# A change to a kernel

A Trainium2 kernel in raw Bass. Each change is traced through the code before it is run; then its result is given, and at the end why.

## The inputs

From the reference program:

~~~python
D_MODEL = 1024
BATCH = 1
SEQ = 256
DEPTH = 2
EPS = 1e-5
HEAD_DIM = 64
SSD_HEADS = 8
SSD_WIDTH = SSD_HEADS * HEAD_DIM
SSD_GROUPS = 2
SSD_STATE = 128
SSD_CHUNK = 128
CONV_K = 4
XBC_WIDTH = SSD_WIDTH + 2 * SSD_GROUPS * SSD_STATE
MOBA_HEADS = 4
MOBA_WIDTH = MOBA_HEADS * HEAD_DIM
MOBA_BLOCK = 256
MOBA_TOPK = 3
MOBA_QBLOCK = 64
SWA_HEADS = 4
SWA_KV_HEADS = 2
SWA_WIDTH = SWA_HEADS * HEAD_DIM
SWA_KV_WIDTH = SWA_KV_HEADS * HEAD_DIM
SWA_WINDOW = 128
SWA_BLOCK = 128
MIX_WIDTH = SSD_WIDTH + MOBA_WIDTH + SWA_WIDTH
N_IN = SSD_WIDTH + XBC_WIDTH + SSD_HEADS + 3 * MOBA_WIDTH + SWA_WIDTH + 2 * SWA_KV_WIDTH
PEER_HEADS = 8
PEER_TOPK = 16
PEER_NKEYS = 128
PEER_EXPERTS = PEER_NKEYS * PEER_NKEYS
PEER_DKEY = 256
PEER_HALF = PEER_DKEY // 2
PEER_CHUNK = 128
NSA_HEADS = 8
NSA_HEAD_DIM = 64
NSA_KV_HEADS = 2
NSA_GROUP = NSA_HEADS // NSA_KV_HEADS
NSA_WIDTH = NSA_HEADS * NSA_HEAD_DIM
KV_WIDTH = NSA_KV_HEADS * NSA_HEAD_DIM
CMP_LEN = 32
CMP_STRIDE = 16
def setup_inputs(seed=0):
    out = dict(first_inputs(seed))
    for name, value in second_inputs(seed + 1).items():
        if name != "x":
            out[name + "_2"] = value
    return out
def setup_inputs(seed=0):
    import zlib
    import numpy as np
    out = dict(_drawn_inputs(seed))
    spreads = {}
    factors = {'norm2_g': 2.884,
     'conv_b': 4.935,
     'ssd_norm_g': 3.953,
     'moba_norm_g': 4.514,
     'swa_sinks': 3.444,
     'swa_norm_g': 4.372,
     'ffn1_pre_g_2': 2.911,
     'ffn1_post_g_2': 3.714,
     'nsa_out_g_2': 3.427,
     'ret_gn_g_2': 6.096,
     'mix_post_g_2': 3.098,
     'xa_pre_g_2': 3.483,
     'xa_post_g_2': 3.343,
     'ffn2_pre_g_2': 5.3,
     'ffn2_post_g_2': 7.359}
    for name, (base, spread) in spreads.items():
        noise = np.random.default_rng([zlib.crc32(name.encode()), seed]).standard_normal(out[name].shape)
        drawn = base * np.exp(spread * noise) if base else spread * noise
        out[name] = __import__('jax').numpy.asarray(drawn.astype(out[name].dtype))
    for name, factor in factors.items():
        out[name] = (out[name] * factor).astype(out[name].dtype)
    return out
~~~

## The kernel

This version passes the check below. Parts that the changes do not touch are left out, as marked.

~~~python
from contextlib import ExitStack
import concourse.bass as bass
import numpy as np
from concourse import mybir
F32 = mybir.dt.float32
F32R = mybir.dt.float32r
BF16 = mybir.dt.bfloat16
U32 = mybir.dt.uint32
ALU = mybir.AluOpType
ACT = mybir.ActivationFunctionType
AX = mybir.AxisListType
P = 128
DEPTH = 2
D = 1024
T = 256
# ... lines 16 to 24 left out
HD = 64
# ... lines 26 to 32 left out
GROUPS = T // 8
# ... lines 34 to 36 left out
AHEAD = CHOOSE + GROUPS // 4 + 2
# ... lines 38 to 54 left out
C_ID, C_STRICT, C_KEEP, C_CAUS, C_BAND, C_IOTA, C_END = np.cumsum([0, 128, 128, 384, 256, 384, 128]).tolist()
# ... lines 56 to 74 left out
    def fill(self, name, n, bank=None, times=1, parts=0, of=None, last=None, start=0):
# ... lines 76 to 93 left out
def plan_first(before=None):
# ... lines 95 to 141 left out
    p.fill("eT", 2, bank=4)
    p.fill("G", 2, bank=6, times=GROUPS)
# ... lines 144 to 148 left out
    for n, (layer, t, u) in enumerate(expert_order()):
# ... lines 150 to 223 left out
def groups_behind(n):
    return range(max(2 * (n - LEAD) - 1, 0), max(min(2 * (n - LEAD) + 1, GROUPS), 0))
# ... lines 226 to 230 left out
class At:
# ... lines 232 to 235 left out
    def bank(self, name, i=0):
        return self.ps[:, self.plan.fills[name, i][0], :]
# ... lines 238 to 243 left out
    def filled(self, name, i=0, it=0):
        if (name, i) in self.plan.last_part:
            return self.part(self.plan, self.l, *self.plan.last_part[name, i]).done()
        b, _, n = self.plan.fills[name, i]
        return self.bf[b], self.l * self.plan.fill_count[b] + it + (self.plan.fill_base[b] + n + 1)
# ... lines 249 to 253 left out
    def empty_sem(self, name, i=0):
        return self.be[self.plan.fills[name, i][0]]
# ... lines 256 to 296 left out
def column(ap, n):
    a = ap.shape[1]
    return ap.rearrange("p (a o) -> p a o", o=1).broadcast_to([ap.shape[0], a, n])
def row(ap, n):
    a = ap.shape[1]
    return ap.rearrange("p (o a) -> p o a", o=1).broadcast_to([ap.shape[0], n, a])
def two_mixers_and_peer_then_nsa_retention_memory(nc, a, out, gates_dram, mem_dram, ada_dram):
    firsts = [plan_first()]
    firsts.append(plan_first(firsts[0]))
    second = plan_second(firsts[1])
    ctx = ExitStack()
    with ctx:
# ... lines 309 to 316 left out
        scr_at = -(-nc.sbuf_base // 32) * 32
        scr = sb("scr", 6144)
# ... lines 319 to 347 left out
        def S(name):
            if name not in signals:
                signals[name] = sem(name)
            return signals[name]
        def expert_part(l, it, n):
            return Part(it + (firsts[l].turn_base + firsts[l].turns - TURNS), n, piece_sems)
        def part(plan, l, name, i, after=0):
# ... lines 355 to 364 left out
        iota = cst[:, C_IOTA:C_IOTA + P]
        def view(buf, at_, n, pat=None, **kw):
            v = buf[:, at_:at_ + n]
            return v.rearrange(pat, **kw) if pat else v
# ... lines 369 to 380 left out
        xs = view(scr, 0, 1024, "p (a n) -> p a n", a=TT)
        xdt = view(scr, 1024, 1024, "p (a n) -> p a n", a=TT)
        Aseg = view(scr, 2048, 768, "p (b n) -> p b n", b=2)
        tmpA = view(work, 0, 1024, "p (b n) -> p b n", b=2)
        tmpX = view(scr, 2048, 2048, "p (a n) -> p a n", a=TT)
        final_g = view(scr, 4864, D)
        hT_all = hT[:, :, :].rearrange("p c t -> p (c t)")
        def ada_bias(c):
            b, at_ = (scr, 0) if c < 4 else (hT_all, 8)
            return b[0:1, (c - at_) * NBLK:(c - at_ + 1) * NBLK]
        late_acc = [view(mod, NBLK * c, NBLK) for c in ADA_BACK]
        def late_sub(s):
            j = s % LATE_BUFS
            return view(*(((scr, 3328), (scr, 3840), (scr, 4352), (scr, 4864), (scr, 5376), (work, 14888),
                           (work, 15400))[j]), NBLK)
        qT = view(work, 0, 4096, "p (c t) -> p c t", c=16)
        sc = view(work, 8192, 4096, "p (g n) -> p g n", g=32)
        sc2 = view(work, 12288, 4096, "p (g n) -> p g n", g=32)
        cand = view(work, 8192, 16 * PCOLS, "p (g n) -> p g n", g=16)
        sc_c = view(work, 12288, 16 * PCOLS, "p (g n) -> p g n", g=16)
        onehot = nc.alloc_sbuf_tensor_at("position_hot", [P, 256, PK], BF16, offset=work_at + 4 * 8192)
        keys = nc.alloc_sbuf_tensor_at("chosen_keys", [P, 16, 2, PK], BF16, offset=scr_at + 4 * 1024)
        V16 = view(scr, 0, 512, "p (g k) -> p g k", g=32)
        I16u = view(scr, 512, 512).bitcast(U32).rearrange("p (g k) -> p g k", g=32)
        Vc = view(scr, 1536, 256, "p (g k) -> p g k", g=16)
        Cu = view(scr, 1792, 256).bitcast(U32).rearrange("p (g k) -> p g k", g=16)
        Cd = view(scr, 3840, 1024).bitcast(U32).rearrange("p (g k) -> p g k", g=4)
        Cf = view(scr, 2048, 1024, "p (g k) -> p g k", g=4)
# ... lines 409 to 417 stand in the diff
        ada_row = [scr[0:1, c:c + NBLK // 2] for c in (512, 5888)]
        def ada_sub(s):
            return view(work, 14336 + NBLK * (s % 4), NBLK)
        gates_in = view(scr, 768, 4096, "p (b g i t) -> p b g i t", b=2, g=16, i=8)
        gact = [view(b, at_ + 1024 * j, 1024, "p (u c t) -> p u c t", u=2, c=2)
                for b, at_, n in ((mod, 2048, 3), (rowp, 0, 3), (work, 0, 14)) for j in range(n)]
        def parts_at(name, shape, at_):
            return nc.alloc_sbuf_tensor_at(name, shape, F32R, offset=at_)
        raw = ring[:, 0:2, :].rearrange("p s (r n) -> p (s r) n", r=2)
        upper = parts_at("weights_upper", [P, 2, PART], ring_at + 4 * 2 * TILE)
        lower = parts_at("weights_lower", [P, 2, PART], ring_at + 4 * 3 * TILE)
        step = (hT_at - mod_at) // (4 * T)
        hT1_span = parts_at("hT1_span", [P, step + KC, T], mod_at)
        hT_up = hT1_span[:, step:step + KC, :]
        hT1 = hT_up, hT1_span[:, 0:KC, :]
        hT1_both = [hT1_span[:, c:c + step + 1:step, :] for c in range(KC)]
# ... lines 434 to 448 left out
        sgate = view(scr, 2048, 1024, "p (b n) -> p b n", b=2)
        sup = view(scr, 3072, 1024, "p (b n) -> p b n", b=2)
# ... lines 451 to 458 left out
        near = [view(b, at_ + 384 * j, 384) for b, at_, n in ((h_all, 0, 5), (work, 9648, 3)) for j in range(n)]
        sel = [view(b, at_ + 384 * j, 384) for b, at_, n in
               ((work, 10800, 3), (work, 1024, 2), (scr, 3072, 2), (work, 14336, 1)) for j in range(n)]
        ro = view(work, 3072, 1024, "p (a n) -> p a n", a=TT)
        Zsum = view(scr, 2048, 960, "p (s j n) -> p s j n", s=2, j=JP)
        retm = view(work, 14832, RH * 384, "p (h n) -> p h n", h=RH)
        memnT = view(scr, 0, 2048, "p (c t) -> p c t", c=KC)
        tmpB = view(scr, 2048, 1024, "p (b n) -> p b n", b=2)
        onsa = view(mod, 0, 1024, "p (a n) -> p a n", a=TT)
        hidc = view(scr, 4096, 512)
        hidcT = view(scr, 4608, 128)
        hidrep = view(scr, 4736, 512, "p (k g n) -> p k g n", k=2, g=2)
        kcT = view(scr, 5248, 32)
        vcbd = view(scr, 5280, 512, "p (g r d) -> p g r d", g=2, r=4)
        cS = view(scr, 5792, 240)
        cPad = view(mod, R2["end"] + 484, 512)
        cPT = view(scr, 4096, 512)
# ... lines 476 to 481 left out
        rS = [view(b, at_ + 384 * j, 384) for b, at_ in ((mod, 0), (scr, 2048)) for j in range(2)]
# ... lines 483 to 493 left out
        def _(sp):
# ... lines 495 to 522 left out
            for l in range(DEPTH):
# ... lines 524 to 530 left out
                def spill(n):
                    for j in range(2):
                        sp.wait_ge(*k.emptied("G", j, 2 * n + 1))
                    sp.dma_start(gates_dram[n], gates_out[n % 2]).then_inc(gates_spilled[n % 2], 16)
                def fetch(n):
                    if n < 2:
                        for b in range(2):
                            sp.wait_ge(gates_spilled[b], l * (16 * GROUPS // 4) + (16 * GROUPS // 4 + 16))
                    else:
                        sp.wait_ge(S("gated"), l * (2 * TURNS) + 4 * (n - 1))
# ... lines 541 to 560 left out
                for n, (layer, t, u) in enumerate(expert_order()):
# ... lines 562 to 571 left out
                    if 0 <= n - LEAD - RAW - 1 < GROUPS // 2:
                        spill(n - LEAD - RAW - 1)
                    if n == LEAD + RAW + GROUPS // 2 + 1:
# ... lines 575 to 582 left out
            for l in range(DEPTH):
                load_raw(second, l, a["parts2"])
# ... lines 585 to 590 left out
        def _(g):
# ... lines 592 to 605 left out
            for l in range(DEPTH):
                g.wait_ge(*part(firsts[l], 0, "wq", 7).lower())
                for n in range(POOLED):
# ... lines 609 to 611 left out
                    g.tensor_tensor(lower[:, p_.r % SPLIT, :], raw[:, p_.r, :],
                                    upper[:, p_.r % SPLIT, :].bitcast(F32), ALU.subtract).then_inc(lower_ready, 1)
        @block.tensor
        def _(pe):
# ... lines 616 to 725 left out
            def by_token_halves(p_, banks, cols, src, chunks, lo_up, signal):
# ... lines 727 to 730 left out
                for t in range(TT):
                    for n in range(2):
                        for j, c in enumerate(chunks):
# ... lines 734 to 737 left out
                    for j, c in enumerate(chunks):
# ... lines 739 to 817 left out
            for l in range(DEPTH):
# ... lines 819 to 826 left out
                for i, c_ in enumerate(ADA_FRONT if l == 0 else ()):
# ... lines 828 to 830 left out
                    for c in range(ADA_DVE, KC):
                        mm(k.bank("ada", i), cT[:, c:c + 1].broadcast_to([P, P]), w[:, c, :], start=(c == ADA_DVE),
# ... lines 833 to 953 left out
                def first_layer(n, t, u):
# ... lines 955 to 957 left out
                    else:
                        second = ("Ux1", t) if u else ("Ux0", 0, t - AHEAD)
                        pe.wait_ge(*k.free(*second))
                        doubled(expert_part(l, 0, n), (k.bank("U", u), k.bank(*second[:2])), hT1, hT1_both)
                def ada_rows(n):
                    for tile in range(ADA_TILES if l + 1 < DEPTH else 0):
                        if ada_sub_step(KC * tile + KC - 1) + 2 == n:
                            pe.wait_ge(*k.free("row", tile))
                            pe.wait_ge(S("ada_used"), KC * tile + KC)
                            mm(k.bank("row", tile)[0:1, :], ones[:, 0:1], ada_acc[tile % 2], start=True, stop=True,
                               skip_group_check=True).then_inc(k.fill_sem("row", tile), 1)
                order = expert_order()
                for n in range(LEAD):
                    first_layer(n, *order[n][1:])
                pe.wait_ge(S("chosen"), l + 1)
                for i in range(2):
                    pe.wait_ge(*k.free("eT", i))
                    for j in range(4 - 2 * i):
                        m = nc.tensor.transpose(k.bank("eT", i)[:, j * P:(j + 1) * P],
# ... lines 977 to 988 stand in the diff
                    for i in groups_behind(n):
                        gate_group(i)
                for i in range(4):
                    pe.wait_ge(*k.free("acc", i))
                    mm(k.bank("acc", i), zeros, cst[:, 0:NBLK], start=True, stop=False, skip_group_check=True)
                def last_piece(up, lo):
                    for t_ in range(TT):
                        for src, w in ((hid_lo, up), (hid_up, up), (hid_up, lo)):
                            for c in range(2):
                                for dh in range(2):
                                    m = mm(k.bank("acc", 2 * t_ + dh), src[:, 1, c, t_ * P:(t_ + 1) * P],
                                           w[:, c, dh * NBLK:(dh + 1) * NBLK], start=False, stop=False,
                                           skip_group_check=True)
                            if t_ == TT - 1 and src is hid_up and w is up:
                                m.then_inc(upper_used, 1)
                        if t_ == TT - 1:
# ... lines 1005 to 1008 left out
                def second_layer(n, t, u):
# ... lines 1010 to 1020 left out
                    pe.wait_ge(S("gated"), l * (2 * TURNS) + t * 2 + (u + 1))
# ... lines 1022 to 1034 left out
            for l in range(DEPTH):
                k = at(second, l)
# ... lines 1037 to 1102 left out
                for i in range(4):
                    s = i // 2
                    p_ = part(second, l, "cw1", i)
# ... lines 1106 to 1221 left out
        def _(act):
# ... lines 1223 to 1234 left out
            def take(k, name, i, dst, func=ACT.Copy, src=None, **kw):
                act.wait_ge(*k.filled(name, i))
                f(dst, k.bank(name, i) if src is None else src, func, **kw).then_inc(k.empty_sem(name, i), 1)
# ... lines 1238 to 1254 left out
            def upper_tokens(k, name, signal, banks=range(4), to=hT_up):
                for i in banks:
                    act.wait_ge(*k.filled(name, i))
# ... lines 1258 to 1260 left out
            act.dma_start(scr[0:1, 0:4 * NBLK], a["ada_b"][0:1, 0:4 * NBLK]).then_inc(S("mod_bias"), 16)
# ... lines 1262 to 1266 left out
            def row1_in(l, c0=0):
                act.dma_start(rowp[:, c0:], a["row1"][l:l + 1, c0:].broadcast_to([P, R1["end"] - c0]))\
# ... lines 1269 to 1271 left out
            def mod_back(c0, c1):
                for b in range(2):
                    act.wait_ge(ada_kept[b], 16 * (c1 * D // NBLK))
                act.dma_start(mod[:, c0 * D:c1 * D], ada_dram[0:1, c0 * D:c1 * D].broadcast_to([P, (c1 - c0) * D]))\
                    .then_inc(S("mod_in"), 16)
            act.dma_start(rowp[:, 0:D], a["row1"][0:1, 0:D].broadcast_to([P, D])).then_inc(S("n1_in"), 16)
# ... lines 1278 to 1285 left out
            for l in range(DEPTH):
# ... lines 1287 to 1290 left out
                for i, c_ in enumerate(ADA_FRONT if l == 0 else ()):
                    if i == len(ADA_FRONT) - 1:
                        upper_tokens(k, "hT", "upper1", (0, 1))
                    take(k, "ada", i, mod[:, c_ * NBLK:(c_ + 1) * NBLK])
# ... lines 1295 to 1297 left out
                def late_take(*tiles):
                    for j in tiles if l == 0 else ():
                        c = ADA_BACK[j]
                        take(k, "late", j, mod[:, c * NBLK:(c + 1) * NBLK])
# ... lines 1302 to 1315 left out
                for i in range(4):
                    if i:
                        ahead("xbc", i)
                    take(k, "xbc", i, xpad[:, 2 * i:2 * i + 2, 3:259])
# ... lines 1320 to 1339 left out
                take(k, "mq", 0, mqk[:, 0:2, :], scale=HD ** -0.5)
                take(k, "mq", 1, mqk[:, 2:4, :])
                late_take(0, 1)
                if l == 0:
                    for i in range(4):
                        take(k, "mT", i, mem_t[:, 2 * i:2 * i + 2, :])
# ... lines 1346 to 1350 left out
                def decays(i):
                    for j in (i, i + 1):
                        take(k, "seg", j, Ldec[:, j, :], ACT.Exp, src=k.bank("seg", j)[:, 0:384])
                decays(0)
                ahead("sq", 0)
                take(k, "sq", 0, sqk[:, 0:2, :], scale=HD ** -0.5)
                decays(2)
                ahead("sq", 1)
                take(k, "sq", 1, sqk[:, 2:4, :])
# ... lines 1360 to 1364 left out
                for t in range(TT):
                    take(k, "z", t, zs[:, t, :], ACT.Silu)
                for i in range(ATT_H):
                    take(k, "mPT", i, mP[:, i, :], src=k.bank("mPT", i)[:, 0:384])
                decays(6)
                for i in range(ATT_H):
                    take(k, "sPT", i, sP[:, i, :], src=k.bank("sPT", i)[:, 0:384])
# ... lines 1372 to 1384 left out
                for i in range(8):
                    ahead("wq", i)
                    for e in range(2):
                        act.wait_ge(*k.filled("wq", 2 * i + e))
# ... lines 1389 to 1393 left out
                for i in range(8):
                    g_ = 16 * (i % 2) + 4 * (i // 2)
                    take(k, "s", i, sc[:, g_:g_ + 4, :])
                late_take(4, 5)
                def gelu(n, t, u):
                    act.wait_ge(*expert_part(l, 0, n).done())
                    if t >= AHEAD:
                        act.wait_ge(S("gated"), l * (2 * TURNS) + (2 * (t - AHEAD) + 2))
                    mine = gact[t % AHEAD][:, u, :, :]
                    if t < AHEAD or l == 0:
                        f(mine, k.bank("U", u), ACT.Gelu).then_inc(k.empty_sem("U", u), 1)
# ... lines 1405 to 1413 left out
                def gates(i):
                    n = i // 2
                    act.wait_ge(gates_spilled[n % 2], l * (16 * GROUPS // 4) + (16 * (n // 2) + 16))
                    for j in range(2):
                        act.wait_ge(*k.filled("G", j, i))
                        f(gates_out[n % 2][:, :, 8 * (i % 2) + 4 * j:8 * (i % 2) + 4 * j + 4],
                          k.bank("G", j).rearrange("p (t i) -> p i t", t=4), ACT.Copy)\
                            .then_inc(k.empty_sem("G", j), 1)
                def ada_take(tile):
                    act.wait_ge(*k.filled("row", tile))
# ... lines 1424 to 1428 left out
                    m.then_inc(k.empty_sem("row", tile), 1)
                for n, (layer, t, u) in enumerate(expert_order()):
# ... lines 1431 to 1434 left out
                    if l + 1 < DEPTH:
# ... lines 1436 to 1440 left out
                        if n == 112:
                            act.wait_ge(S("gated"), 2 * (AHEAD + 3))
                            mod_back(2, 5)
                        if n == 118:
                            act.wait_ge(S("gated"), 2 * (AHEAD + 6))
# ... lines 1446 to 1455 left out
                    if n == 2 * AHEAD:
# ... lines 1457 to 1459 left out
                        else:
                            act.dma_start(final_g, a["final_g"].rearrange("(o n) -> o n", o=1).broadcast_to([P, D]))\
# ... lines 1462 to 1473 left out
            act.wait_ge(S("gated"), DEPTH * 2 * TURNS)
            def rows(l, name, n, signal):
                act.dma_start(mod[:, R2[name]:R2[name] + n],
                              a["row2"][bass.ds(l, 1), R2[name]:R2[name] + n].broadcast_to([P, n]))\
                    .then_inc(S(signal), 16)
            upper_part(part(second, 0, "f1gu", 0))
# ... lines 1480 to 1489 left out
            for t in range(TT):
# ... lines 1491 to 1493 left out
                if t == 0:
                    upper_part(part(second, 0, "f1gu", 1))
# ... lines 1496 to 1499 left out
            for l in range(DEPTH):
                k = at(second, l)
                def upper_gains(name, g0):
                    for i in range(4):
                        act.wait_ge(*k.filled(name, i))
# ... lines 1505 to 1509 left out
                def ahead(name, first_, n=1):
                    parts_ahead(second, l, name, first_, n)
                def first_halves_of(name, dst, i, signal, **kw):
                    for e in range(2):
                        act.wait_ge(*k.filled(name, 2 * i + e))
                        act.sem_inc(S("held"), 1)
                        m = f(dst[:, 2 * i + e, :], k.bank(name, 2 * i + e)[:, 0:T], ACT.Copy, **kw)
                    m.then_inc(S(signal), 1)
                def after(n, name, i, factor):
# ... lines 1519 to 1523 left out
                    else:
                        act.wait_ge(*k.filled(name, i))
# ... lines 1526 to 1530 left out
                def ffn(name, n):
# ... lines 1532 to 1543 left out
                    for i in range(0, FC, 2):
                        j = i // 2
                        past = n // 3 * (FC // 2) + j
                        def first_halves(dst, part_):
                            for e in range(2):
                                act.wait_ge(*k.filled(name + "gu", 2 * part_ + e))
                                act.sem_inc(S("held"), 1)
                                m = f(dst[:, e * T:(e + 1) * T], k.bank(name + "gu", 2 * part_ + e)[:, 0:T], ACT.Copy)
# ... lines 1552 to 1566 left out
                    if name == "f2" and l + 1 < DEPTH:
                        upper_part(part(second, l + 1, "f1gu", 0))
# ... lines 1569 to 1572 left out
                    elif l + 1 < DEPTH:
                        upper_part(part(second, l + 1, "f1gu", 1))
# ... lines 1575 to 1578 left out
                for i in range(2):
                    ahead("nin", i)
                    take(k, "nin", i, qn[:, 2 * i:2 * i + 2, :], scale=HD ** -0.5)
                ahead("nin", 2, 2)
                for i in range(4, 6):
                    c = 2 * (i % 2)
                    ahead("nin", i)
                    take(k, "nin", i, kk[:, c:c + 2, :])
                ahead("nsv", 0, 2)
                for t in range(TT):
                    act.wait_ge(*k.filled("nsv", t))
                    act.sem_inc(S("held"), 1)
                    f(stat(152 + 24 * t, 24), k.bank("nsv", t)[:, 256:280], ACT.Sigmoid)
                for t in range(TT):
                    f(vt2[:, t, 0:256], k.bank("nsv", t)[:, 0:256], ACT.Copy).then_inc(k.empty_sem("nsv", t), 1)
                softmax_exp(near, NSA_H, 40, 56, "wmax", l + 1, "wexp")
                for i in range(2):
                    ahead("ret", i)
                    take(k, "ret", i, qr[:, 2 * i:2 * i + 2, :])
                softmax_exp(sel, NSA_H, 88, 104, "lmax", l + 1, "lexp")
                for i in range(2):
                    ahead("ret", 2 + i)
                    take(k, "ret", 2 + i, kr[:, 2 * i:2 * i + 2, :])
                ahead("rv", 0, 2)
                for i in range(NSA_H):
                    take(k, "wPT", i, near[i], src=k.bank("wPT", i)[:, 0:384])
                ahead("cw1", 0, 4)
                act.wait_ge(*k.filled("hid"))
                f(hidc[0:30, :], k.bank("hid")[0:30, :], ACT.Silu).then_inc(k.empty_sem("hid"), 1)
                for i in range(NSA_H):
                    take(k, "lPT", i, sel[i], src=k.bank("lPT", i)[:, 0:384])
# ... lines 1610 to 1613 left out
                act.wait_ge(*k.filled("lO", 1))
# ... lines 1615 to 1619 left out
                for t in range(TT):
                    take(k, "rg", t, gr[:, t, :], ACT.Silu)
# ... lines 1622 to 1643 left out
                for i in range(4):
                    if i % 2 == 0:
                        ahead("xv", i, 2)
                    take(k, "xv", i, vx[:, i % 2, (i // 2) * NBLK:(i // 2 + 1) * NBLK])
# ... lines 1648 to 1652 left out
                for i in range(XH):
# ... lines 1654 to 1658 left out
                    m.then_inc(k.empty_sem("xS", i), 1)
                for i in range(XH):
                    take(k, "xPT", i, PTx[:, i, :])
# ... lines 1662 to 1675 left out
        def _(v):
            def mean_squares(parts, n):
                for j, (src, junk) in enumerate(parts):
# ... lines 1679 to 1686 left out
            def take(k, name, i, dst, src=None, scale=1.0):
                v.wait_ge(*k.filled(name, i))
                v.tensor_scalar(dst, k.bank(name, i) if src is None else src, scale, None, ALU.mult)\
                    .then_inc(k.empty_sem(name, i), 1)
            def masked_max(k, name, i, bias, dst, heads, top):
                v.wait_ge(*k.filled(name, i))
                v.sem_inc(S("held"), 1)
                for t in range(TT):
                    c = slice(0, P) if t == 0 else slice(P, 3 * P)
                    j = top + t * heads + i
                    m = v.tensor_tensor_reduce(out=dst[:, c], in0=k.bank(name, i)[:, c], in1=bias[:, c],
                                               scale=1.0, scalar=LOWEST, op0=ALU.add, op1=ALU.max,
                                               accum_out=st[:, j:j + 1])
                m.then_inc(k.empty_sem(name, i), 1)
            def lower_part(p_):
# ... lines 1702 to 1704 left out
                v.tensor_tensor(lower[:, s, :], raw[:, p_.r, :], upper[:, s, :].bitcast(F32), ALU.subtract)\
# ... lines 1706 to 1710 left out
            def lower_tokens(k, name, lower_, signal, before, banks=range(4), upper_=hT_up):
                for n, i in enumerate(banks):
                    v.wait_ge(S(signal), before + (n + 1))
                    v.tensor_tensor(lower_[:, 2 * i:2 * i + 2, :].rearrange("p c t -> p (c t)"), k.bank(name, i),
                                    upper_[:, 2 * i:2 * i + 2, :].bitcast(F32).rearrange("p c t -> p (c t)"),
                                    ALU.subtract).then_inc(k.empty_sem(name, i), 1)
# ... lines 1717 to 1722 left out
            for l in range(DEPTH):
# ... lines 1724 to 1745 left out
                for i, c_ in enumerate(ADA_FRONT if l == 0 else ()):
# ... lines 1747 to 1809 left out
                for tap in range(1, 4):
# ... lines 1811 to 1818 left out
                    if tap == 1:
                        ahead("wint", 0)
                        ahead("wint", 1)
                        for t in range(TT):
                            take(k, "wint", t, vt[:, t, :], src=k.bank("wint", t)[:, 0:392])
# ... lines 1824 to 1830 left out
                    elif tap == 2:
# ... lines 1832 to 1834 left out
                        v.tensor_scalar(eq, y, 1.0, None, ALU.is_equal)
# ... lines 1836 to 1854 left out
                def seg_in(i):
                    if i >= 2:
                        v.wait_ge(*k.filled("seg", i - 2))
# ... lines 1858 to 1882 left out
                for t in range(TT):
                    v.wait_ge(*k.filled("xs", t))
                    v.tensor_tensor(xdt[:, t, :].rearrange("p (h d) -> p h d", d=HD),
                                    k.bank("xs", t).rearrange("p (h d) -> p h d", d=HD),
                                    column(stat(136 + 8 * t, 8), HD), ALU.mult)
                    v.tensor_tensor(xs[:, t, :].rearrange("p (h d) -> p h d", d=HD),
                                    k.bank("xs", t).rearrange("p (h d) -> p h d", d=HD),
                                    column(rowp[:, R1["dsk"]:R1["dsk"] + 8], HD), ALU.mult)\
                        .then_inc(k.empty_sem("xs", t), 1)
                for g_ in range(2):
                    v.wait_ge(*k.filled("cb", g_))
                    v.tensor_tensor(cbm[:, g_, :], k.bank("cb", g_)[:, 0:384], keep, ALU.mult)\
                        .then_inc(k.empty_sem("cb", g_), 1)
# ... lines 1896 to 1901 left out
                v.tensor_tensor(halves(224, 4), sink, halves(200, 4), ALU.subtract)
# ... lines 1903 to 1922 left out
                for name, c0, rc in (("mO", 512, 232), ("sO", 768, 240)):
                    v.wait_ge(*k.filled(name))
                    for t in range(TT):
                        m = v.tensor_tensor(h[:, t, c0:c0 + 256].rearrange("p (h d) -> p h d", d=HD),
                                            k.bank(name)[:, t * T:(t + 1) * T].rearrange("p (h d) -> p h d", d=HD),
                                            column(stat(rc + 4 * t, 4), HD), ALU.mult)
                    m.then_inc(k.empty_sem(name), 1)
                v.drain()
                parts = [(t, c0, 256, g0) for c0, g0 in ((512, R1["moba"]), (768, R1["swa"])) for t in range(TT)]
                mean_squares([(h[:, t, c0:c0 + n], tmpA[:, j // 2, (j % 2) * n:(j % 2 + 1) * n])
                              for j, (t, c0, n, _) in enumerate(parts)], [256] * 4)
                rstd("one", 2 * l + 1, EPS1)
                for j, (t, c0, n, g0) in enumerate(parts):
# ... lines 1936 to 1938 left out
                for t in range(TT):
                    v.wait_ge(*k.filled("y", t))
                    v.tensor_tensor(h[:, t, 0:SSD_W], k.bank("y", t), xs[:, t, :], ALU.add)\
                        .then_inc(k.empty_sem("y", t), 1)
# ... lines 1943 to 1964 left out
                for nb in range(2):
                    c = slice(nb * NBLK, (nb + 1) * NBLK)
                    for t in range(TT):
                        if nb == 1 and t == 0:
                            v.wait_ge(S("early1"), l + 1)
                        else:
                            v.wait_ge(*k.filled("wout", 2 * nb + t))
                        v.tensor_tensor(tmpA[:, t, :], k.bank("wout", 2 * nb + t), mod[:, 2 * D:3 * D][:, c], ALU.mult)\
                            .then_inc(k.empty_sem("wout", 2 * nb + t), 1)
# ... lines 1974 to 1985 left out
                for i in range(8):
# ... lines 1987 to 1990 left out
                    for e in range(2):
                        v.tensor_tensor(qT[:, 2 * i + e, :], k.bank("wq", 2 * i + e)[:, T:2 * T], qT[:, 2 * i + e, :],
                                        ALU.add).then_inc(k.empty_sem("wq", 2 * i + e), 1)
# ... lines 1994 to 2016 left out
                for a0, a1, n, at_ in ((0, PROWS, PK, 0), (PROWS, PK, 4, PROWS * PK)):
                    shape = [P, 16, a1 - a0, n]
                    v.tensor_tensor(cand[:, :, at_:at_ + (a1 - a0) * n].rearrange("p g (a b) -> p g a b", b=n),
                                    pair[:, :, 0, a0:a1].rearrange("p g (a o) -> p g a o", o=1).broadcast_to(shape),
                                    pair[:, :, 1, 0:n].rearrange("p g (o b) -> p g o b", o=1).broadcast_to(shape),
# ... lines 2022 to 2025 left out
                v.tensor_tensor(gate, Vc[:, :, :], Vc[:, :, 0:1].broadcast_to([P, 16, PK]), ALU.subtract)\
# ... lines 2027 to 2029 left out
                for j, (op, n) in enumerate(((ALU.logical_shift_right, 4), (ALU.bitwise_and, 15),
# ... lines 2031 to 2038 left out
                v.scalar_tensor_tensor(out=Cf[:, 2, :], in0=Cf[:, 2, :], scalar=float(PROWS - PROWS * PK // 4),
                                       in1=Cf[:, 0, :], op0=ALU.add, op1=ALU.subtract)
                v.tensor_tensor(Cf[:, 3, :], Cf[:, 3, :], Cf[:, 1, :], ALU.subtract)
# ... lines 2042 to 2045 left out
                for e in range(2):
                    n = POOLED + 1 + 4 * e
                    v.drain()
                    v.tensor_tensor(onehot[:, :, :], column(Cf[:, e, :], PK), row(iota[:, 0:PK], 256), ALU.is_equal)
                    lower_part(expert_part(l, 0, n))
                    v.drain()
                    o = onehot[:, :, :].rearrange("p (g k) j -> p g k j", g=16)
                    v.tensor_tensor(o, o, keys[:, :, e, :].rearrange("p g (o j) -> p g o j", o=1)
                                    .broadcast_to([P, 16, PK, PK]), ALU.mult)
                    lower_part(expert_part(l, 0, n + 1))
                    v.drain()
                    v.tensor_reduce(E3[:, e, :], onehot[:, :, :], AX.X, ALU.add)
                    for i in range(n + 2, n + 4 - e):
                        lower_part(expert_part(l, 0, i))
                v.wait_ge(S("gexp"), l + 1)
                v.tensor_reduce(stat(248, 16), gate, AX.X, ALU.add)
                v.drain()
                v.reciprocal(stat(248, 16), stat(248, 16))
                v.drain()
# ... lines 2065 to 2083 stand in the diff
                    if t < AHEAD or l == 0:
                        v.wait_ge(*k.emptied("U", u, t))
                    else:
                        v.wait_ge(S("gelu"), 2 * (t - AHEAD) + u + 1)
                    i0 = 4 * (t % 2) + 2 * u
                    def tokens(ap):
                        return ap.rearrange("p c (g t) -> p c g t", t=16)
                    g_ = gates_in[:, t // 2 % 2, :, i0:i0 + 2, :].rearrange("p g c t -> p c g t")
                    act_ = tokens(gact[t % AHEAD][:, u, :, :])
                    v.tensor_tensor(tokens(hid_up[:, u, :, :]), act_, g_, ALU.mult)
                    v.tensor_tensor(act_, act_, g_, ALU.mult)
                    v.drain()
                    v.tensor_tensor(hid_lo[:, u, :, :], gact[t % AHEAD][:, u, :, :], hid_up[:, u, :, :].bitcast(F32),
                                    ALU.subtract).then_inc(S("gated"), 1)
                def ada_piece(s):
                    tile, i = divmod(s, KC)
                    acc = ada_acc[tile % 2]
                    if i == 0:
                        if tile >= 2:
                            v.wait_ge(*k.filled("row", tile - 2))
                        v.wait_ge(S("ada_bias_in"), 16 * tile + 16)
                        v.sem_inc(S("held"), 1)
                    v.wait_ge(ada_landed[s % 4], 16 * (s // 4) + 16)
                    v.drain()
                    v.scalar_tensor_tensor(out=acc, in0=ada_sub(s), scalar=cT[:, i:i + 1],
                                           in1=acc if i else ada_bias_row, op0=ALU.mult, op1=ALU.add)\
                        .then_inc(S("ada_used"), 1)
                def halves_added(t, u):
                    v.wait_ge(S("hidden_first"), 2 * (t - AHEAD) + u + 1)
                    mine = gact[t % AHEAD][:, u, :, :]
                    second = ("Ux1", t) if u else ("Ux0", 0)
                    v.tensor_tensor(mine[:, 0, :], k.bank("U", u)[:, T:2 * T], mine[:, 0, :], ALU.add)\
                        .then_inc(k.empty_sem("U", u), 1)
# ... lines 2117 to 2123 stand in the diff
                        continue
                    if layer == 1 and t + 1 < TURNS:
                        v.wait_ge(*expert_part(l, 0, n).done())
                        gate_hidden(t + 1, u)
                    if n + SPLIT < EXPERTS:
                        lower_part(expert_part(l, 0, n + SPLIT))
                    elif l + 1 < DEPTH and n + 1 < EXPERTS:
                        lower_part(part(firsts[l + 1], 0, "xbc", n + SPLIT - EXPERTS))
# ... lines 2132 to 2138 stand in the diff
                        for s in range(ADA_SUBS):
                            if ada_sub_step(s) == n:
                                ada_piece(s)
                        if n == 122:
                            v.wait_ge(S("mod_in"), 32)
                            v.wait_ge(S("par1_in"), 32)
                            v.sem_inc(S("held"), 1)
                            v.scalar_tensor_tensor(out=mod[:, D:2 * D], in0=mod[:, D:2 * D], scalar=1.0,
                                                   in1=rowp[:, R1["n1"]:R1["n1"] + D], op0=ALU.add, op1=ALU.mult)
                    if n == 2 * AHEAD - 2:
                        gate_hidden(0, 0)
                        gate_hidden(0, 1)
                if l:
                    lower_part(part(second, 0, "f1gu", 0))
                    v.wait_ge(S("mod_in"), 48)
                for t in range(TT):
                    for nb in range(2):
                        i = 2 * t + nb
                        v.wait_ge(*k.filled("acc", i))
                        v.tensor_tensor(tmpX[:, t, nb * NBLK:(nb + 1) * NBLK], k.bank("acc", i),
                                        mod[:, 5 * D + nb * NBLK:5 * D + (nb + 1) * NBLK], ALU.mult)\
                            .then_inc(k.empty_sem("acc", i), 1)
# ... lines 2161 to 2170 left out
            for l in range(DEPTH):
                k = at(second, l)
                def ahead(name, first_, n=1):
                    parts_ahead(second, l, name, first_, n)
                def lower_next(name, i):
                    lower_part(part(second, l, name, i))
# ... lines 2177 to 2183 left out
                def gained(n, name, g0, nb, tokens=range(TT)):
                    c = slice(nb * NBLK, (nb + 1) * NBLK)
                    for t in tokens:
# ... lines 2187 to 2189 left out
                        if nb == 0:
                            m.then_inc(k.empty_sem(name, t), 1)
# ... lines 2192 to 2201 left out
                def post_norm(n, name, g0, next_part=None):
                    for t in range(TT):
                        gained(n, name, g0, 1, (t,))
                        reciprocal_of(t, 4 * n + 3 + t).then_inc(k.empty_sem(name, 2 + t), 1)
# ... lines 2206 to 2218 left out
                def second_halves(name, dst, i, signal, scale=1.0):
                    v.wait_ge(S(signal), l * 4 + (i + 1))
                    v.sem_inc(S("held"), 1)
                    for e in range(2):
                        d_ = dst[:, 2 * i + e, :]
                        v.scalar_tensor_tensor(out=d_, in0=k.bank(name, 2 * i + e)[:, T:2 * T], scalar=scale, in1=d_,
                                               op0=ALU.mult, op1=ALU.add).then_inc(k.empty_sem(name, 2 * i + e), 1)
                def gains(name, g0, value):
                    for i in range(4):
                        v.wait_ge(S("upper_gain"), value + (i + 1))
                        v.sem_inc(S("held"), 1)
                        for c in (2 * i, 2 * i + 1):
                            m = v.scalar_tensor_tensor(out=hT2[1][:, c, :],
# ... lines 2232 to 2234 left out
                                                       op1=ALU.subtract)
                        m.then_inc(k.empty_sem(name, i), 1)
                def ffn(name, n):
# ... lines 2238 to 2250 left out
                    def halves_added(dst, i):
                        for e in range(2):
# ... lines 2253 to 2255 left out
                            d_ = dst[:, e * T:(e + 1) * T]
                            v.tensor_tensor(d_, k.bank(name + "gu", 2 * i + e)[:, T:2 * T], d_, ALU.add)\
                                .then_inc(k.empty_sem(name + "gu", 2 * i + e), 1)
                    for i in range(0, FC, 2):
# ... lines 2260 to 2262 left out
                        if i == 0:
                            v.wait_ge(*k.filled(name + "R"))
                            v.tensor_copy(rstd_row, k.bank(name + "R")[:, 0:T]).then_inc(k.empty_sem(name + "R"), 1)
# ... lines 2266 to 2277 left out
                        v.tensor_tensor(hid2[1][:, i:i + 2, :].rearrange("p c t -> p (c t)"), gate_,
                                        hid2[0][:, i:i + 2, :].bitcast(F32).rearrange("p c t -> p (c t)"),
                                        ALU.subtract).then_inc(S("hidden"), 1)
# ... lines 2281 to 2296 left out
                for s in range(2):
                    i = 2 + s
                    ahead("nin", i)
                    v.wait_ge(*k.filled("nin", i))
                    b = k.bank("nin", i).rearrange("p (g t) -> p g t", g=2)
                    v.tensor_copy(Z[0:HD, 2 * s:2 * s + 2, :], b[0:HD])
                    v.tensor_copy(Z[HD:P, 2 * s:2 * s + 2, 0:T - 1], b[HD:P, :, 1:T]).then_inc(k.empty_sem("nin", i), 1)
# ... lines 2304 to 2317 left out
                v.tensor_tensor(Zp2[1][:, :, :, :], Zsum, Zp2[0][:, :, :, :].bitcast(F32), ALU.subtract)\
                    .then_inc(S("zp"), 1)
                def maxima(name, dst, top, signal):
                    for i in range(NSA_H):
                        masked_max(k, name, i, alibi[:, i, :], dst[i], NSA_H, top)
# ... lines 2323 to 2332 left out
                def combine(name, br):
                    for t in range(TT):
                        v.wait_ge(*k.filled(name, t))
                        src = k.bank(name, t).rearrange("p (h d) -> p h d", d=HD)
                        fa = column(fac[:, br, t * NSA_H:(t + 1) * NSA_H], HD)
                        if br == 2:
                            dst = onsa[:, t, :].rearrange("p (h d) -> p h d", d=HD)
                            v.tensor_tensor(dst, src, fa, ALU.mult).then_inc(k.empty_sem(name, t), 1)
                        else:
                            v.tensor_tensor(tmpB[:, t, :].rearrange("p (h d) -> p h d", d=HD), src, fa, ALU.mult)\
                                .then_inc(k.empty_sem(name, t), 1)
# ... lines 2344 to 2350 left out
                for i in range(RH):
                    v.wait_ge(*k.filled("rS", i))
                    v.tensor_tensor(rS[i], k.bank("rS", i)[:, 0:384], retm[:, i, :], ALU.mult)\
                        .then_inc(k.empty_sem("rS", i), 1)
                ahead("rv", 0, 2)
                for t in range(TT):
                    take(k, "rv", t, vr[:, t, :])
# ... lines 2358 to 2361 left out
                for t in range(TT):
                    v.wait_ge(*k.filled("rO", t))
                    v.tensor_copy(ro[:, t, :], k.bank("rO", t)).then_inc(k.empty_sem("rO", t), 1)
# ... lines 2365 to 2371 left out
                for t in range(TT):
                    v.tensor_tensor(roh[t], roh[t], column(stat(248 + 4 * t, 4), P), ALU.subtract)
# ... lines 2374 to 2388 left out
                v.wait_ge(*k.filled("hidT"))
# ... lines 2390 to 2395 left out
                m.then_inc(k.empty_sem("hidT"), 1)
                v.wait_ge(*k.filled("kc"))
# ... lines 2398 to 2402 left out
                m.then_inc(k.empty_sem("kc"), 1)
                ahead("rg", 0)
                v.wait_ge(S("ret_rstd"), l + 1)
                for t in range(TT):
                    v.tensor_tensor(roh[t], roh[t], column(stat(264 + 4 * t, 4), P), ALU.mult)
# ... lines 2408 to 2413 left out
                for c in range(KC):
                    m = v.scalar_tensor_tensor(out=memT2[1][:, c, :], in0=memnT[:, c, :],
                                               scalar=colp[:, K2["mem"] + c:K2["mem"] + c + 1],
                                               in1=memT2[0][:, c, :].bitcast(F32), op0=ALU.mult, op1=ALU.subtract)
# ... lines 2418 to 2422 left out
                v.wait_ge(*k.filled("cS"))
                v.tensor_tensor(cS, k.bank("cS")[:, 0:240], cb3, ALU.add).then_inc(k.empty_sem("cS"), 1)
# ... lines 2425 to 2427 left out
                v.tensor_tensor(c3, c3, column(stat(120, 16), NCMP), ALU.subtract).then_inc(S("cmax"), 1)
# ... lines 2429 to 2440 left out
                v.tensor_tensor(cPad.rearrange("p (r n) -> p r n", n=32)[:, :, 0:NCMP], c3,
                                column(stat(136, 16), NCMP), ALU.mult).then_inc(S("cprob"), 1)
                v.wait_ge(*k.filled("cPT"))
                v.tensor_copy(cPT[:, :], k.bank("cPT")).then_inc(k.empty_sem("cPT"), 1)
# ... lines 2445 to 2470 left out
                for i in range(XH):
                    v.wait_ge(*k.filled("xS", i))
# ... lines 2473 to 2529 left out
def weight_tiles(w, rows=D):
    kk, n = w.shape
# ... lines 2532 to 2537 left out
def t_tiles(w):
    kk, n = w.shape
# ... lines 2540 to 2545 left out
def kernel(**inputs):
# ... lines 2547 to 2594 left out
    aps = {n: nc.dram_tensor("in_" + n, v.shape, F32, kind="ExternalInput").ap() for n, v in arrays.items()}
# ... lines 2596 to 2602 left out
~~~

## The check

Each version is built for the chip and then run in the instruction-level simulator with its race detector on. The run must end, and the outputs must be finite and agree with the reference within bounds. A version can fail by a data race, a semaphore race, a deadlock, NaN or inf, wrong values, a read of memory that it has not written, or a refusal by the build. The simulator fills memory that was never written with NaN and refuses most reads of bytes that still belong to an earlier tile. The race detector takes semaphore waits and drains, with what follows from them, as order. Queue order serves between TensorE's matmuls and transposes, except in the row-tile case below; on another engine it does not order a compute instruction's write after an earlier compute instruction's read, whatever the distance. It also counts as data races, when nothing orders them, two engines on one PSUM bank and 32-partition quadrant, reads included; two matmuls from different row tiles of one tiling mode into one bank and quadrant; and two Pool instructions in which different Q7 cores both read or both write the same 16 partitions, the cores being counted from each operand's start partition. A wait on an engine's compute instruction covers its earlier compute instructions. Most reads of SBUF or PSUM bytes last written under another tensor's name are refused, padding included.

## Change 1, to the kernel above

~~~diff
--- before.py
+++ after.py
@@ -409,9 +409,14 @@
         far = view(scr, 4864, 256)
         E3 = view(scr, 3072, 768, "p (a t) -> p a t", a=3)
         gate = E3[:, 2, :].rearrange("p (g k) -> p g k", k=PK)
-        ET = view(scr, 0, 768, "p (a t) -> p a t", a=3)
-        hotA = view(scr, 768, 2048, "p (b t i) -> p b t i", b=2, t=8)
-        hotB = view(scr, 2816, 2048, "p (b t i) -> p b t i", b=2, t=8)
+        def halves_at(name, shape, at_):
+            return nc.alloc_sbuf_tensor_at(name, shape, BF16, offset=scr_at + 4 * at_)
+        place2 = halves_at("places_twice", [P, GROUPS, 2, 8, 2], 0)
+        iota16 = halves_at("iota_halves", [P, P // 2, 2], 512)
+        hot = halves_at("hot", [P, 2, 2, 8, P], 768)
+        gated = halves_at("gated_hot", [P, 2, 2, 8, P], 2816)
+        gate2 = halves_at("gates_twice", [P, 3, T, 2], 4864)
+        gate_rest = view(scr, 768, 2 * T, "p (a t) -> p a t", a=2)
         gates_out = [view(b, at_, 2048, "p (i t) -> p i t", t=16) for b, at_ in ((h_all, 0), (work, 14336))]
         ada_acc = [view(scr, 4864 + NBLK * j, NBLK) for j in range(2)]
         ada_bias_row = view(scr, 0, NBLK)
@@ -977,12 +982,14 @@
                                                 E3[:, 2 * i + j // 2, (j % 2) * P:(j % 2 + 1) * P], ident)
                     m.then_inc(k.fill_sem("eT", i), 1)
                 def gate_group(i):
+                    b = i % 2
+                    pe.wait_ge(S("hot"), l * GROUPS + (i + 1))
                     for j in range(2):
-                        pe.wait_ge(S("hot"), l * (2 * GROUPS) + (2 * i + j + 1))
                         pe.wait_ge(*k.free("G", j, i))
-                        for t in range(4):
-                            m = mm(k.bank("G", j)[:, t * P:(t + 1) * P], hotA[:, i % 2, 4 * j + t, :],
-                                   hotB[:, i % 2, 4 * j + t, :], start=True, stop=True, skip_group_check=True)
+                        for t in range(4 * j, 4 * j + 4):
+                            for n, w in enumerate((gated[:, b, 0, t, :], gated[:, b, 1, t, :], hot[:, b, 1, t, :])):
+                                m = mm(k.bank("G", j)[:, (t % 4) * P:(t % 4 + 1) * P], hot[:, b, 0, t, :], w,
+                                       start=(n == 0), stop=(n == 2), skip_group_check=True)
                         m.then_inc(k.fill_sem("G", j), 1)
                 for n in range(LEAD, 2 * AHEAD):
                     first_layer(n, *order[n][1:])
@@ -2065,19 +2072,43 @@
                 v.tensor_tensor(gate, gate, column(stat(248, 16), PK), ALU.mult).then_inc(S("chosen"), 1)
                 for n in range(POOLED + 8, LEAD + 1):
                     lower_part(expert_part(l, 0, n))
-                take(k, "eT", 0, ET[:, 0:2, :])
-                take(k, "eT", 1, ET[:, 2, :], src=k.bank("eT", 1)[:, 0:T])
-                v.drain()
-                def hot(i):
+                v.tensor_copy(iota16[:, :, :].rearrange("p i d -> p (i d)"), iota)
+                v.wait_ge(*k.filled("eT", 1))
+                gates_ = k.bank("eT", 1)[:, 0:T]
+                v.tensor_copy(gate2[:, 0, :, :], column(gates_, 2))
+                v.wait_ge(*k.filled("eT", 0))
+                for e in range(2):
+                    m = v.tensor_copy(place2[:, :, e, :, :].rearrange("p g t d -> p g t d"),
+                                      k.bank("eT", 0)[:, e * T:(e + 1) * T].rearrange("p (g t o) -> p g t o", t=8, o=1)
+                                      .broadcast_to([P, GROUPS, 8, 2]))
+                m.then_inc(k.empty_sem("eT", 0), 1)
+                v.drain()
+                v.tensor_tensor(gate_rest[:, 0, :], gates_, gate2[:, 0, :, 0], ALU.subtract)\
+                    .then_inc(k.empty_sem("eT", 1), 1)
+                v.drain()
+                v.tensor_copy(gate2[:, 1, :, :], column(gate_rest[:, 0, :], 2))
+                v.drain()
+                v.tensor_tensor(gate_rest[:, 1, :], gate_rest[:, 0, :], gate2[:, 1, :, 0], ALU.subtract)
+                v.drain()
+                v.tensor_copy(gate2[:, 2, :, :], column(gate_rest[:, 1, :], 2))
+                v.drain()
+                def hot_group(i):
                     if i >= 2:
                         v.wait_ge(*k.filled("G", 1, i - 2))
-                    for j in range(8):
-                        t = 8 * i + j
-                        v.tensor_scalar(hotA[:, i % 2, j, :], iota, ET[:, 0, t:t + 1], None, ALU.is_equal)
-                        m = v.tensor_scalar(hotB[:, i % 2, j, :], iota, ET[:, 1, t:t + 1], ET[:, 2, t:t + 1],
-                                            ALU.is_equal, ALU.mult)
-                        if j % 4 == 3:
-                            m.then_inc(S("hot"), 1)
+                    b = i % 2
+                    v.tensor_tensor(hot[:, b, :, :, :].rearrange("p e t (i d) -> p (e t) i d", d=2),
+                                    iota16[:, :, :].rearrange("p (o i) d -> p o i d", o=1)
+                                    .broadcast_to([P, 16, P // 2, 2]),
+                                    place2[:, i, :, :, :].rearrange("p e (t o) d -> p (e t) o d", o=1)
+                                    .broadcast_to([P, 16, P // 2, 2]), ALU.is_equal)
+                    v.drain()
+                    second = hot[:, b, 1, :, :].rearrange("p t (i d) -> p t i d", d=2)
+                    for n in range(3):
+                        dst = second if n == 2 else gated[:, b, n, :, :].rearrange("p t (i d) -> p t i d", d=2)
+                        m = v.tensor_tensor(dst, second, gate2[:, n, 8 * i:8 * i + 8, :]
+                                            .rearrange("p (t o) d -> p t o d", o=1)
+                                            .broadcast_to([P, 8, P // 2, 2]), ALU.mult)
+                    m.then_inc(S("hot"), 1)
                 def gate_hidden(t, u):
                     if u == 0 and t % 2 == 0:
                         v.wait_ge(gates_landed[t // 2 % 2], l * (16 * TURNS // 4) + (16 * (t // 4) + 16))
@@ -2117,7 +2148,7 @@
                     v.tensor_tensor(mine[:, 1, :], k.bank(*second)[:, T:2 * T], mine[:, 1, :], ALU.add)\
                         .then_inc(k.empty_sem(*second), 1)
                     v.drain().then_inc(S("hidden_sum"), 1)
-                hot(0)
+                hot_group(0)
                 lower_part(expert_part(l, 0, LEAD + 1))
                 for n, (layer, t, u) in enumerate(expert_order()):
                     if n < LEAD:
@@ -2132,7 +2163,7 @@
                     if l and layer == 0 and t >= AHEAD:
                         halves_added(t, u)
                     for i in groups_behind(n + 1) if n < EXPERTS - 1 else ():
-                        hot(i)
+                        hot_group(i)
                     if l + 1 < DEPTH:
                         if n == 2 * AHEAD - 3:
                             v.memset(ada_bias_row, 0.0).then_inc(S("bias_zero"), 1)
~~~

### Trace

1. Hunks in order.
   - Views: `ET`, `hotA`, `hotB` (F32 views of `scr`) go. BF16 tensors arrive in the same storage: `place2`, `iota16`, `hot`, `gated`, `gate2`, plus the `scr` view `gate_rest`.
   - PE: `gate_group` waits once on "hot" and issues three accumulating matmuls per token into banks "G".
   - DVE: the two `take`s of "eT" become copies and a three-term split of the gates; `hot(i)` becomes `hot_group(i)`.
   - Two call sites are renamed.

2. Extents in 4-byte words of `scr` (6144).
   - `place2`: 32·2·8·2 = 1024 halves = 512 words, 0–512.
   - `iota16`: 128 halves, 512–576.
   - `hot`: 2·2·8·128 = 4096 halves, 768–2816.
   - `gated`: 2816–4864.
   - `gate2`: 3·256·2 = 1536 halves, 4864–5632.
   - `gate_rest`: 768–1280, inside `hot`.

   All fit. The old set ended at 4864, so `gate2` is the new tenant. Its neighbours there include `far`, `ada_acc` (4864–5888), `final_g` (4864–5888) and `late_sub`.

3. Does `ada_acc` overwrite `gate2` while groups still need it? `groups_behind(n+1)` yields its last index, 31, at n+1-LEAD = 16, so the last `hot_group` runs at n = LEAD+15. `ada_piece` takes `ada_bias_row` as input, which `v.memset(ada_bias_row, 0.0)` zeroes at n = 2·AHEAD-3 = 2·CHOOSE+17. LEAD is in unprinted lines. That memset (0–512) already destroyed part of the old `ET` (0–768), so the passing code needed its last group before it. `ada_piece` also runs `v.drain()` before writing `acc`, which orders it after the last reads of `gate2`. For `place2`, the drain inside `hot_group` follows its only read, so the memset is ordered too.

4. `final_g` is an ACT DMA in layer 1 at n == 2·AHEAD. ACT's `gates(31)` waits `k.filled("G", j, 31)`; PE fills that only after "hot" reaches 32+32, signalled by the last multiply that reads `gate2`. PE issues group 31 at n = LEAD+16, within `range(LEAD, 2 * AHEAD)`. The ACT lines that place `gates` are left out. SP's `spill` runs up to n = LEAD+RAW+GROUPS//2 and needs the ACT gates, so an ACT position before 2·AHEAD is indicated, though not printed. No fault is shown.

5. Old contents under the new writes.
   - `iota16` is written before any eT wait, over `I16u`; DVE's use of those indices precedes the many drains of the one-hot loop.
   - `gate2` follows `filled("eT", 1)`; PE transposed only after "chosen", signalled by DVE after its work on `far`.
   - `gated` covers `E3` (3072–3840), which PE reads for the transposes; both eT waits precede the first `hot_group`.
   - In layer 1, layer 0's `ada_acc` reads by PE precede the eT transposes on PE, so that wait covers them.

6. First reads, by name. `place2`, `iota16` and `gate2` are rewritten whole in each layer under their own names. `gate_rest` is written through `scr` and read through `scr`. `hot` is written whole for buffer b before `second` reads it, and `gated` before PE reads it. Afterwards `gates_in` is filled by DMA, and `ada_acc` and `ada_bias_row` are written before they are read. Nothing printed reads across names.

7. DVE split, instruction by instruction. `gate2[:,0]` and `place2` are written, drained, then the subtraction reads `gate2[:, 0, :, 0]`. A drain precedes each of the following dependent steps. The last read of `gate_rest` is followed by a drain before `hot_group(0)` writes `hot` over it. Bank eT 1 is released by the subtraction, the second and last reader; eT 0 by the e=1 copy, a wait on which covers e=0. One increment per fill each, as with `take`.

8. Shapes. `hot[:, b]` becomes [P,16,64,2], since e and t merge at steps 1024 and 128. `place2[:, i]` gives [P,16,1,2], merging steps 16 and 2, broadcast to 64. `second` is [P,8,64,2] and the gate operand [P,8,1,2]. Three free dims at most, as in the `o, o, keys` multiply. Each instruction has at most one PSUM input, and VectorE may read PSUM. Outputs are in SBUF, so BF16 is legal.

9. `hot_group` for i = 0, 1, 2, 31. Groups 0 and 1 use b = 0, 1 with no wait. Group 2 waits `filled("G", 1, 0)`, after PE's last matmul on b = 0, j = 1; earlier PE reads precede it. Group 31 waits for group 29. PE waits `l * GROUPS + (i + 1)`: 1, 2, 3, 32, then 33 to 64 in layer 1, against 32 increments per layer. No circular wait: group i needs only G of i-2.

10. Does the third multiply race? n = 0 and n = 1 read `second`; n = 2 reads and writes `second` with no drain between. The check says DVE queue order does not order a write after an earlier read. This is the sharpest suspicion. The multiply itself streams `second` through the identical pattern as in0 and writes each element after reading it. `gate_hidden` has the same shape: `act_` is read into `hid_up`, then `v.tensor_tensor(act_, act_, g_, ALU.mult)` follows without a drain, and that version is reported clean. That is measured evidence about the detector for a read followed by an in-place update, not a rule. The Trainium skill does not state such ordering for VectorE; its page on that engine warns of read-after-write, which is drained here. The risk stays open; the evidence leans to clean.

11. Values. Indices and iota are 0–127, exact in BF16. Three BF16 terms carry about 24 bits of the gate. The three products share `hot[:, b, 0]`, and the in-place result supplies the third. With 0/1 factors every product is exact, summed in fp32.

12. PSUM. Per token `start=(n == 0)` clears the bank's bits, as the Trainium skill's PSUM page says, but not the data. Each token's three matmuls finish before the next start, and the finished 128 columns stay as data. No group is open across another's start. Full 128-row tiles raise no row-tile issue. The body of `mm` is left out; BF16 on both operands is legal for TensorE.

13. Names. `hot` is now the tensor, and the old function of that name is gone at both call sites. `second` inside `hot_group` is local and does not shadow the plan elsewhere.

14. Weighing. No certain fault was found. The riskiest access is the in-place n = 2 write of `second` after two undrained reads, which would be a data race; the passing `act_` pair is the line that speaks for it. Second is `final_g` over `gate2`, closed by the G wait on ACT if `gates(31)` precedes it. The forecast is a pass, with a data race the main alternative.

Verdict before the run: it passes the check (chance of passing: 71 in 100).

### Result

The version passed the check. It also gave the right result on a Trainium2 chip.

## Why change 1 passed

A near version failed with a data race:

~~~text
RaceCondition: Single-core race (core 0)
READ(gates_twice_55) without proper synchronization with prior op WRITE(gates_twice_55) which is DVE instruction #591, but this READ is only synchronized with DVE instructions through #588.
Prior Instruction I-29994 : DVE TensorCopy wait:S[bank5_filled]>=9 out=[dt.bfloat16@gates_twice_55_set:[[1536, 128], [1, 512]]] in=[dt.float32@ps_set+2560:[[4096, 128], [1, 256], [0, 2]]] 
Current Instruction I-29998 : DVE TensorTensor out=[dt.float32@scr_set+768:[[6144, 128], [1, 256]]] in=[dt.float32@ps_set+2560:[[4096, 128], [1, 256]], dt.bfloat16@gates_twice_55_set:[[1536, 128], [2, 256]]] op=AluOpType.subtract  update:S[bank5_emptied]++1
~~~

From that version to this one:

~~~diff
--- before.py
+++ after.py
@@ -2083,4 +2083,5 @@
                                       .broadcast_to([P, GROUPS, 8, 2]))
                 m.then_inc(k.empty_sem("eT", 0), 1)
+                v.drain()
                 v.tensor_tensor(gate_rest[:, 0, :], gates_, gate2[:, 0, :, 0], ALU.subtract)\
                     .then_inc(k.empty_sem("eT", 1), 1)
~~~

The place that could most easily break is the first step of the gate split. `v.tensor_copy(gate2[:, 0, :, :], column(gates_, 2))` writes the first BF16 term, and the subtraction reads it back as `gate2[:, 0, :, 0]` on the same engine. The `v.drain()` after the two `place2` copies orders them.

The near version lacks exactly that drain. Its message names this pair: the write is I-29994, the TensorCopy from `ps_set+2560`, and the read is I-29998, the TensorTensor subtract into `scr_set+768`, which is `gate_rest`. The read is synchronized only through DVE instruction #588, while the write is #591.

The deciding rule comes from the check and the message: queue position on DVE does not order a read after a write, and a wait or drain does. The VectorE skill page agrees that the pipeline flush does not make a same-engine read-after-write safe, but it also says that one intervening DVE op removed the staleness measured there. Two `place2` copies stand between here, so harm to the near version on a chip is unclear (not run). The later split steps each have their own drain.

The trace in hindsight. Step 7 decided it: "`gate2[:,0]` and `place2` are written, drained, then the subtraction reads", which is the pair in the near version's message. Step 14 ranked a different access as riskiest, the in-place multiply.

Recounted: group 31 runs at n = LEAD+15 on DVE, 2·AHEAD-3 is 2·CHOOSE+17, `gate2` spans 4864–5632, and "hot" gets 32 increments per layer.

Step 10's open doubt is settled for the checker by the pass, and the chip run gave the right result. Step 4 rests on the unprinted ACT position of `gates(31)`, step 5 on the left-out lines that use `I16u` and `far`, step 3 on the unprinted LEAD, and step 12 on the body of `mm`.

To carry over. When a value is split into successive terms on VectorE, check that a drain or a wait stands between the write of each term and the subtraction that reads it back, even with other VectorE instructions in between.
